# Early weight loads on two queues, retuned schedule costs and priorities, and a reworked final residual and RMS-norm stage

A Trainium2 kernel in Tile, reviewed for correctness before it was run.

## The reference

~~~python
import jax, jax.numpy as jnp
from jax import lax
import numpy as np
D_MODEL = 1024
BATCH = 1
SEQ = 256
DEPTH = 1
N_HEADS = 16
HEAD_DIM = D_MODEL // N_HEADS
N_MIXERS = 2
MOBA_BLOCK = 256
MOBA_TOPK = 3
MOBA_Q_CHUNK = 64
SB_Q_BLOCK = 128
NORM_EPS = 1e-6
kernel_name = "moba_stickbreaking_interleaved_hybrid"
def rms_norm(x, g):
    xf = x.astype(jnp.float32)
    y = xf * lax.rsqrt(jnp.mean(xf * xf, axis=-1, keepdims=True) + NORM_EPS)
    return (y * g.astype(jnp.float32)).astype(x.dtype)
def alibi_slopes(n_heads):
    return jnp.asarray(2.0 ** (-8.0 * np.arange(1, n_heads + 1) / n_heads), dtype=jnp.float32)
def moba_attention(q, k, v):
    b, h, s, dh = q.shape
    n_blk = -(-s // MOBA_BLOCK)
    s_pad = n_blk * MOBA_BLOCK
    pad = ((0, 0), (0, 0), (0, s_pad - s), (0, 0))
    qp, kp, vp = jnp.pad(q, pad), jnp.pad(k, pad), jnp.pad(v, pad)
    k_blk = kp.reshape(b, h, n_blk, MOBA_BLOCK, dh)
    v_blk = vp.reshape(b, h, n_blk, MOBA_BLOCK, dh)
    k_mean = jnp.mean(k_blk.astype(jnp.float32), axis=3)
    n_sel = min(MOBA_TOPK, n_blk - 1)
    n_chunks = s_pad // MOBA_Q_CHUNK
    slopes = alibi_slopes(h)
    scale = dh ** -0.5
    blk_ar = jnp.arange(MOBA_BLOCK)
    def one_chunk(idx):
        bi = idx // n_chunks
        q0 = (idx % n_chunks) * MOBA_Q_CHUNK
        qf = lax.dynamic_slice_in_dim(qp[bi], q0, MOBA_Q_CHUNK, axis=1).astype(jnp.float32)
        cur = q0 // MOBA_BLOCK
        t_pos = q0 + jnp.arange(MOBA_Q_CHUNK)
        kb, vb = k_blk[bi], v_blk[bi]
        own_k = lax.dynamic_index_in_dim(kb, cur, axis=1, keepdims=False).astype(jnp.float32)
        own_v = lax.dynamic_index_in_dim(vb, cur, axis=1, keepdims=False).astype(jnp.float32)
        s_own = cur * MOBA_BLOCK + blk_ar
        dist_own = (t_pos[:, None] - s_own[None, :]).astype(jnp.float32)
        logit_own = jnp.einsum('hqd,hkd->hqk', qf, own_k) * scale - slopes[:, None, None] * dist_own[None]
        logit_own = jnp.where((s_own[None, :] <= t_pos[:, None])[None], logit_own, -jnp.inf)
        if n_sel == 0:
            probs = jax.nn.softmax(logit_own, axis=-1)
            return jnp.einsum('hqk,hkd->hqd', probs, own_v)
        gate = jnp.einsum('hqd,hnd->hqn', qf, k_mean[bi])
        gate = jnp.where((jnp.arange(n_blk) < cur)[None, None, :], gate, -jnp.inf)
        _, sel = lax.top_k(gate, n_sel)
        sel_valid = sel < cur
        k_sel = jax.vmap(lambda kh, ih: kh[ih])(kb, sel).astype(jnp.float32)
        v_sel = jax.vmap(lambda vh, ih: vh[ih])(vb, sel).astype(jnp.float32)
        s_sel = sel[..., None] * MOBA_BLOCK + blk_ar
        dist_sel = (t_pos[None, :, None, None] - s_sel).astype(jnp.float32)
        logit_sel = jnp.einsum('hqd,hqnkd->hqnk', qf, k_sel) * scale - slopes[:, None, None, None] * dist_sel
        logit_sel = jnp.where(sel_valid[..., None], logit_sel, -jnp.inf)
        n_past = n_sel * MOBA_BLOCK
        logits = jnp.concatenate([logit_sel.reshape(h, MOBA_Q_CHUNK, n_past), logit_own], axis=-1)
        probs = jax.nn.softmax(logits, axis=-1)
        p_sel = probs[..., :n_past].reshape(h, MOBA_Q_CHUNK, n_sel, MOBA_BLOCK)
        p_own = probs[..., n_past:]
        return (jnp.einsum('hqnk,hqnkd->hqd', p_sel, v_sel)
                + jnp.einsum('hqk,hkd->hqd', p_own, own_v))
    outs = lax.map(one_chunk, jnp.arange(b * n_chunks))
    outs = outs.reshape(b, n_chunks, h, MOBA_Q_CHUNK, dh).transpose(0, 2, 1, 3, 4)
    return outs.reshape(b, h, s_pad, dh)[:, :, :s].astype(q.dtype)
def stick_breaking_attention(q, k, v):
    b, h, s, dh = q.shape
    n_qb = s // SB_Q_BLOCK
    scale = dh ** -0.5
    s_pos = jnp.arange(s)
    def one_block(idx):
        bi = idx // n_qb
        q0 = (idx % n_qb) * SB_Q_BLOCK
        qf = lax.dynamic_slice_in_dim(q[bi], q0, SB_Q_BLOCK, axis=1).astype(jnp.float32)
        z = jnp.einsum('hqd,hkd->hqk', qf, k[bi].astype(jnp.float32)) * scale
        t_pos = q0 + jnp.arange(SB_Q_BLOCK)
        strict = (s_pos[None, :] < t_pos[:, None])[None]
        log_1m_beta = jnp.where(strict, jax.nn.log_sigmoid(-z), 0.0)
        suffix = lax.cumsum(log_1m_beta, axis=2, reverse=True) - log_1m_beta
        w = jnp.where(strict, jnp.exp(jax.nn.log_sigmoid(z) + suffix), 0.0)
        return jnp.einsum('hqk,hkd->hqd', w, v[bi].astype(jnp.float32))
    outs = lax.map(one_block, jnp.arange(b * n_qb))
    outs = outs.reshape(b, n_qb, h, SB_Q_BLOCK, dh).transpose(0, 2, 1, 3, 4)
    return outs.reshape(b, h, s, dh).astype(q.dtype)
def mixer_branch(hn, w_in, w_out, mixer_id):
    b, s, d = hn.shape
    proj = jnp.einsum('bsd,de->bse', hn, w_in)
    q, k, v, z = jnp.split(proj, 4, axis=-1)
    to_heads = lambda t: t.reshape(b, s, N_HEADS, HEAD_DIM).transpose(0, 2, 1, 3)
    if mixer_id == 0:
        o = moba_attention(to_heads(q), to_heads(k), to_heads(v))
    else:
        o = stick_breaking_attention(to_heads(q), to_heads(k), to_heads(v))
    o = o.transpose(0, 2, 1, 3).reshape(b, s, d)
    return jnp.einsum('bse,ed->bsd', o * jax.nn.silu(z), w_out)
def setup_inputs(seed: int = 0) -> dict:
    key = jax.random.key(seed)
    k_x, k_g, k_in, k_out, k_f = jax.random.split(key, 5)
    x = jax.random.normal(k_x, (BATCH, SEQ, D_MODEL), jnp.float32)
    norm_g = 1.0 + 0.02 * jax.random.normal(k_g, (DEPTH, D_MODEL), jnp.float32)
    w_in = jax.random.normal(k_in, (DEPTH, D_MODEL, 4 * D_MODEL), jnp.float32) * D_MODEL ** -0.5
    w_out = jax.random.normal(k_out, (DEPTH, D_MODEL, D_MODEL), jnp.float32) * D_MODEL ** -0.5
    final_g = 1.0 + 0.02 * jax.random.normal(k_f, (D_MODEL,), jnp.float32)
    return {"x": x, "norm_g": norm_g, "w_in": w_in, "w_out": w_out, "final_g": final_g}
def reference(x, norm_g, w_in, w_out, final_g):
    h = x
    for i in range(DEPTH):
        h = h + mixer_branch(rms_norm(h, norm_g[i]), w_in[i], w_out[i], i % N_MIXERS)
    return rms_norm(h, final_g)
_drawn_inputs = setup_inputs
def setup_inputs(seed=0):
    import zlib
    import numpy as np
    out = dict(_drawn_inputs(seed))
    spreads = {}
    factors = {'norm_g': 6.975, 'final_g': 2.877}
    for name, (base, spread) in spreads.items():
        noise = np.random.default_rng([zlib.crc32(name.encode()), seed]).standard_normal(out[name].shape)
        drawn = base * np.exp(spread * noise) if base else spread * noise
        out[name] = __import__('jax').numpy.asarray(drawn.astype(out[name].dtype))
    for name, factor in factors.items():
        out[name] = (out[name] * factor).astype(out[name].dtype)
    return out
~~~

## The kernel before

This version passed the check below.

~~~python
from contextlib import ExitStack
import concourse.bass as bass
import concourse.tile as tile
from concourse import mybir
from concourse._compat import with_exitstack
from concourse.masks import make_identity
F32 = mybir.dt.float32
F32R = mybir.dt.float32r
BF16 = mybir.dt.bfloat16
AF = mybir.ActivationFunctionType
OP = mybir.AluOpType
S = 256
D = 1024
H = 16
DH = 64
P = 128
ND = D // P
NS = S // P
NP = H // 2
EPS = 1e-6
MASKED = 3.0e38
HALF = (slice(0, DH), slice(DH, P))
BLK = ((slice(0, 128), slice(128, 256)), (slice(128, 384), slice(0, 256)))
class Plan:
    def __init__(self):
        self.tasks = []
        self.last = {}
    def add(self, engine, cost, due, fn, reads=(), writes=(), lat=0.12, slack=0.0):
        n = len(self.tasks)
        deps = set()
        for r in reads:
            w, rs = self.last.setdefault(r, (None, []))
            if w is not None:
                deps.add(w)
            rs.append(n)
        for r in writes:
            w, rs = self.last.get(r, (None, []))
            deps.update(rs)
            if w is not None:
                deps.add(w)
            self.last[r] = (n, [])
        deps.discard(n)
        self.tasks.append((engine, cost, due, fn, deps, lat, slack))
        return n
    def order(self):
        n = len(self.tasks)
        left = [len(t[4]) for t in self.tasks]
        users = [[] for _ in range(n)]
        for i, t in enumerate(self.tasks):
            for d in t[4]:
                users[d].append(i)
        ready = [0.0] * n
        open_ = {}
        for i, t in enumerate(self.tasks):
            open_.setdefault(t[0], [])
            if not left[i]:
                open_[t[0]].append(i)
        free = dict.fromkeys(open_, 0.0)
        wire = 0.0
        out = []
        for _ in range(n):
            best = None
            for e, c in open_.items():
                if not c:
                    continue
                t0 = max(free[e], min(ready[i] for i in c))
                i = min((i for i in c if ready[i] <= t0), key=lambda i: (self.tasks[i][2], i))
                if best is None or (t0, i) < best:
                    best = (t0, i)
            t0, i = best
            e, cost, due, fn, deps, lat, slack = self.tasks[i]
            open_[e].remove(i)
            if e == "SP":
                free[e] = t0 + 0.43
                wire = end = max(wire, t0 + 1.9) + cost
            else:
                free[e] = end = t0 + cost
            out.append((t0, i))
            for u in users[i]:
                ready[u] = max(ready[u], end + lat + self.tasks[u][6])
                left[u] -= 1
                if not left[u]:
                    open_[self.tasks[u][0]].append(u)
        self.starts = sorted(out)
        return [self.tasks[i][3] for _, i in self.starts]
@with_exitstack
def hybrid_trunk(ctx: ExitStack, tc: tile.TileContext, x, norm_g, w_in, w_out, final_g, out):
    nc = tc.nc
    x2 = x.rearrange("b s d -> (b s) d")
    out2 = out.rearrange("b s d -> (b s) d")
    wi = w_in[0].rearrange("(t p) e -> p t e", p=P)
    wo = w_out[0].rearrange("(t p) e -> p t e", p=P)
    one = ctx.enter_context(tc.tile_pool(name="one", bufs=1))
    ps = ctx.enter_context(tc.tile_pool(name="ps", bufs=1, space=bass.MemoryType.PSUM))
    ctx.enter_context(tc.manual_schedule())
    def sb(name, shape, dtype=F32):
        return one.tile(shape, dtype, name=name)
    xs = [sb(f"xs{j}", [P, D]) for j in range(NS)]
    gr, gT = sb("gr", [ND, P]), sb("gT", [P, ND])
    warm, tabl = sb("warm", [P, 256], BF16), sb("tabl", [P, 1])
    ident, mhalf = sb("ident", [P, P]), sb("mhalf", [P, 2])
    dist, bias = sb("dist", [P, S]), sb("bias", [P, H, S])
    zs = sb("zs", [P, ND, S])
    sb("pad0", [P, 24])
    gh, gl = sb("gh", [P, ND, S], F32R), sb("gl", [P, ND, S], F32R)
    sb("pad1", [P, 16])
    nh, nlo = sb("nh", [P, ND, S], F32R), sb("nlo", [P, ND, S], F32R)
    rbc, v, fg = sb("rbc", [P, S]), sb("v", [P, NS, D]), sb("fg", [P, D])
    ss, ms, rstd = sb("ss", [P, NS]), sb("ms", [P, NS]), sb("rstd", [P, NS])
    NRAW, NSPL = 5, 5
    raw = [sb(f"raw{i}", [P, 2 * D]) for i in range(NRAW)]
    sb("pad2", [P, 24])
    wh = [sb(f"wh{i}", [P, D], F32R) for i in range(NSPL)]
    wl = [sb(f"wl{i}", [P, D], F32R) for i in range(NSPL)]
    NQ = 2
    qq = [sb(f"qq{i}", [P, 2, S], F32R) for i in range(NQ)]
    sb("pad3", [P, 16])
    kk = [sb(f"kk{i}", [P, 2, S], F32R) for i in range(NQ)]
    kl = [sb(f"kl{i}", [P, 2, S], F32R) for i in range(NQ)]
    NN = 3
    nl = [sb(f"nl{i}", [P, 2, 384]) for i in range(NN)]
    st = [sb(f"st{i}", [P, 3, 2, 2]) for i in range(NN)]
    pT = [sb(f"pT{i}", [P, 2, 384]) for i in range(2)]
    gt = [sb(f"gt{i}", [P, S]) for i in range(2)]
    ssf, ssq, rf = sb("ssf", [P, NS, 2]), sb("ssq", [P, 1]), sb("rf", [P, NS])
    bank = [ps.tile([P, 512], F32, name=f"bank{i}") for i in range(8)]
    nc.vector.memset(warm, 0.0)
    nc.scalar.activation(tabl, warm[:, :1], AF.Silu)
    make_identity(nc, ident)
    nc.vector.memset(mhalf, -0.5)
    plan = Plan()
    add = plan.add
    V, A, G, T, Q = "DVE", "ACT", "POOL", "PE", "SP"
    def make_dist():
        nc.gpsimd.iota(dist, pattern=[[-1, S]], base=P, channel_multiplier=1,
                       allow_small_or_imprecise_dtypes=True)
        nc.gpsimd.affine_select(dist, dist, pattern=[[-1, S]], compare_op=OP.is_ge, fill=MASKED,
                                base=P, channel_multiplier=1)
    def make_bias(h):
        nc.scalar.activation(bias[:, h, :], dist, AF.Copy, scale=2.0 ** (-8.0 * (h + 1) / H))
    ROW, UNIT = 2.82, 2.81
    PAIR = 2 * UNIT + 2.3
    V0 = 6.0
    Z0 = V0 + ND * ROW
    A0 = Z0 + ND * UNIT
    O0 = A0 + NP * PAIR
    FIRST = -1000.0
    slot = {}
    loads = 0
    def next_raw():
        nonlocal loads
        loads += 1
        return (loads - 1) % NRAW
    def dma(kb, due, dst, src, writes, reads=()):
        add(Q, kb / 345.0, due, lambda: nc.sync.dma_start(dst, src), reads, writes, lat=0.15)
    def load_x(c, j):
        a = slice(c * 256, c * 256 + 256)
        dma(128, 0.1 * c, xs[j][:, a], x2[j * P:(j + 1) * P, a], [("x", c, j)])
    def load_row(key, w, t, c0, due, parts=1):
        if t % 2 == 0:
            slot[key, t] = next_raw()
        s = slot[key, t] = slot[key, t - t % 2]
        n = D // parts
        for i in range(parts):
            o = (t % 2) * D + i * n
            dma(512 / parts, due, raw[s][:, o:o + n], w[:, t, c0 + i * n:c0 + i * n + n],
                [("raw", s, t % 2, k) for k in range(2)[i if parts == 2 else 0:i + 1 if parts == 2 else 2]])
    def load_cols(key, u, c0, due):
        s = next_raw()
        slot[key, u] = slot[key, u + 1] = s
        dma(1024, due, raw[s].rearrange("p (t e) -> p t e", t=ND), wi[:, :, c0:c0 + 256],
            [("raw", s, i, k) for i in range(2) for k in range(2)])
    def cols_of(key, u):
        return raw[slot[key, u]].rearrange("p (t e) -> p t e", t=ND)[:, :, (u % 2) * P:(u % 2 + 1) * P]
    def row_of(key, t):
        return raw[slot[key, t]][:, (t % 2) * D:(t % 2 + 1) * D]
    spl = {}
    nspl = 0
    def split(key, u, src, start, parts=1, grid=None):
        nonlocal nspl
        s = spl[key, u] = nspl % NSPL
        nspl += 1
        n = D // parts
        h_, l_, src = wh[s], wl[s], src
        if grid:
            h_, l_ = (t.rearrange("p (t e) -> p t e", t=grid) for t in (h_, l_))
        for i in range(parts):
            a = slice(i * n, i * n + n) if not grid else slice(0, grid)
            ks = [i] if parts == 2 else [0, 1]
            rw = [("raw", slot[key, u], h, k) for h in [u % 2] for k in ks]
            if grid:
                rw = [("raw", slot[key, u], h, k) for h in range(2) for k in range(2)]
            hi, lo, sr = h_[:, a], l_[:, a], src[:, a]
            add(A, 0.1 + 0.93 / parts, start - 3.0, lambda hi=hi, sr=sr: nc.scalar.copy(hi, sr),
                rw, [("wh", s, k) for k in ks])
            add(V, 0.15 + 1.07 / parts, start - 1.8,
                lambda lo=lo, hi=hi, sr=sr: nc.vector.tensor_sub(lo, sr, hi.bitcast(F32)),
                rw + [("wh", s, k) for k in ks], [("wl", s, k) for k in ks])
    def split_of(s, ks=(0, 1)):
        return [(w, s, k) for w in ("wh", "wl") for k in ks]
    def mm3(acc, ah, al, bh, bl, start, stop):
        nc.tensor.matmul(acc, ah, bh, start=start, stop=False)
        nc.tensor.matmul(acc, al, bh, start=False, stop=False)
        nc.tensor.matmul(acc, ah, bl, start=False, stop=stop)
    def mm3_cols(acc, ah, al, bh, bl, start, stop):
        nc.tensor.matmul(acc, ah, bh, start=start, stop=False)
        nc.tensor.matmul(acc, ah, bl, start=False, stop=False)
        nc.tensor.matmul(acc, al, bh, start=False, stop=stop)
    def row_mm(key, t, j, b, cols, ah, al, reads, due, start, stop, first=None):
        s = spl[key, t]
        n = cols.stop - cols.start
        q = slice(j * P, (j + 1) * P)
        add(T, 0.00137 * n, due,
            lambda: mm3(bank[b][:, :n], ah[:, t, q], al[:, t, q], wh[s][:, cols], wl[s][:, cols], start, stop),
            reads + split_of(s, sorted({cols.start // 512, (cols.stop - 1) // 512})), [("b", b)])
    def cols_unit(key, u, b, due):
        s = spl[key, u]
        h_, l_ = (w[s].rearrange("p (t e) -> p t e", t=ND) for w in (wh, wl))
        def step(g):
            for d in (2 * g, 2 * g + 1):
                mm3_cols(bank[b][:, :S], h_[:, d, :], l_[:, d, :], nh[:, d, :], nlo[:, d, :], d == 0, d == ND - 1)
        for g in range(4):
            add(T, 0.70, due + 0.70 * g, lambda g=g: step(g), split_of(s) + [("n", g)], [("b", b)], lat=0.25)
    add(Q, 0.01, 0.05, lambda: nc.sync.dma_start(gr, norm_g[0].rearrange("(t p) -> t p", p=P)), [], ["gr"])
    for i in range(14):
        add(T, 0.21, -2000 + i, lambda: nc.tensor.matmul(bank[7][:, :256], warm[:, :P], warm, start=True, stop=True),
            [], [("b", 7)])
    def g_transpose():
        nc.tensor.transpose(bank[6][:, :ND], gr, ident[:ND, :ND])
    def x_transpose(c):
        for d in (2 * c, 2 * c + 1):
            for j in range(NS):
                o = (d % 2) * S + j * P
                nc.tensor.transpose(bank[4 + c % 2][:, o:o + P], xs[j][:, d * P:(d + 1) * P], ident)
    def x_of(d):
        return bank[4 + d // 2 % 2][:, (d % 2) * S:(d % 2) * S + S]
    for j in range(NS):
        load_x(0, j)
    load_row("v", wi, 0, 2 * D, 0.2, parts=2)
    load_row("v", wi, 1, 2 * D, 0.3)
    for c in range(1, 4):
        for j in range(NS):
            load_x(c, j)
        load_row("v", wi, c + 1, 2 * D, 0.3 + c)
    for t in range(5, ND):
        load_row("v", wi, t, 2 * D, 0.3 + t)
    add(T, 0.1, FIRST, g_transpose, ["gr"], [("b", 6)], lat=0.25)
    add(V, 0.17, 0, lambda: nc.vector.tensor_copy(gT, bank[6][:, :ND]), [("b", 6)], ["gT"])
    for c in range(4):
        add(T, 0.45, FIRST + c, lambda c=c: x_transpose(c), [("x", c, 0), ("x", c, 1)], [("b", 4 + c % 2)], lat=0.25)
        for d in (2 * c, 2 * c + 1):
            due = V0 + ROW * d - 2.5
            add(A, 0.42, due, lambda d=d: nc.scalar.activation(zs[:, d, :], x_of(d), AF.Copy, scale=gT[:, d:d + 1]),
                [("b", 4 + c % 2), "gT"], [("zs", d)])
            add(V, 0.27, due + 0.5, lambda d=d: nc.vector.tensor_copy(gh[:, d, :], zs[:, d, :]),
                [("zs", d)], [("gh", d)])
            add(V, 0.42, due + 1.0,
                lambda d=d: nc.vector.tensor_sub(gl[:, d, :], zs[:, d, :], gh[:, d, :].bitcast(F32)),
                [("zs", d), ("gh", d)], [("gl", d)])
            split("v", d, row_of("v", d), V0 + ROW * d, parts=2 if d == 0 else 1)
            for n in range(2):
                for j in range(NS):
                    row_mm("v", d, j, 2 * j + n, slice(n * 512, n * 512 + 512), gh, gl, [("gh", d), ("gl", d)],
                           V0 + ROW * d + 0.7 * (2 * n + j), d == 0, d == ND - 1)
    for j in range(NS):
        add(A, 1.3, V0 + 9 + 2 * j,
            lambda j=j: nc.scalar.activation(v[:, j, :], xs[j], AF.Square, accum_out=ss[:, j:j + 1]),
            [("x", c, j) for c in range(4)], [("v", j, 0), ("v", j, 1), ("ss", j)])
    add(V, 0.14, V0 + 12, lambda: nc.vector.tensor_scalar(ms, ss, 1.0 / D, EPS, op0=OP.mult, op1=OP.add),
        [("ss", 0), ("ss", 1)], ["ms"])
    add(G, 0.8, V0 + 12, lambda: nc.gpsimd.tensor_tensor(rstd, ms, mhalf, op=OP.pow), ["ms"], ["rstd"])
    def spread():
        for j in range(NS):
            nc.tensor.transpose(bank[6][:, j * P:(j + 1) * P], rstd[:, j:j + 1].to_broadcast([P, P]), ident)
    add(T, 0.22, FIRST, spread, ["rstd"], [("b", 6)], lat=0.25, slack=0.2)
    add(A, 0.4, V0 + 13, lambda: nc.scalar.copy(rbc, bank[6][:, :S]), [("b", 6)], ["rbc"])
    for c in range(4):
        a = slice(2 * c, 2 * c + 2)
        z2 = [("zs", 2 * c), ("zs", 2 * c + 1)]
        due = Z0 - 5 + c
        add(V, 0.62, due, lambda a=a: nc.vector.tensor_mul(zs[:, a, :], zs[:, a, :],
                                                         rbc.unsqueeze(1).to_broadcast([P, 2, S])), ["rbc"] + z2, z2)
        add(A, 0.63, due + 0.7, lambda a=a: nc.scalar.copy(nh[:, a, :], zs[:, a, :]), z2, [("nhi", c)])
        add(V, 0.62, due + 1.4,
            lambda a=a: nc.vector.tensor_sub(nlo[:, a, :], zs[:, a, :], nh[:, a, :].bitcast(F32)),
            z2 + [("nhi", c)], [("n", c)])
    for n in range(2):
        for j in range(NS):
            b, a = 2 * j + n, slice(n * 512, n * 512 + 512)
            if j == 0:
                add(A, 0.69, Z0 + 1 + n, lambda b=b, a=a, j=j: nc.scalar.activation(
                    v[:, j, a], bank[b], AF.Copy, scale=rstd[:, j:j + 1]), [("b", b), "rstd"], [("v", j, n)])
            else:
                add(V, 0.69, Z0 + 1 + n, lambda b=b, a=a, j=j: nc.vector.tensor_scalar(
                    v[:, j, a], bank[b], rstd[:, j:j + 1], None, op0=OP.mult), [("b", b), "rstd"], [("v", j, n)])
    for i in range(ND):
        start = Z0 + UNIT * i
        if i % 2 == 0:
            load_cols("z", i, 3 * D + i * P, start - 12)
        split("z", i, cols_of("z", i), start, grid=ND)
        b = 4 + i % 2
        cols_unit("z", i, b, start)
        add(A, 0.42, start + UNIT + 1, lambda i=i, b=b: nc.scalar.activation(zs[:, i, :], bank[b][:, :S], AF.Silu),
            [("b", b), "silu"], [("zs", i)])
        if i == 0:
            add(G, 1.0, 5.0, make_dist, [], ["dist"])
            for k in range(NQ):
                add(G, 0.5, 6.0 + k, lambda k=k: nc.gpsimd.memset(kl[k].bitcast(F32), 0.0), [], [("kl", k), ("kl", k, 0), ("kl", k, 1)])
        for h in (2 * i, 2 * i + 1):
            add(A, 0.4, Z0 + 1.3 * h, lambda h=h: make_bias(h), ["dist"], [("bias", h)])
    dma(512, A0 - 12, fg, bass.AP(tensor=final_g.tensor, offset=final_g.offset, ap=[[0, P], [1, D]]), ["fg"])
    def hi_q(p, b):
        for a in range(2):
            nc.scalar.activation(qq[p % NQ][HALF[a], a, :], bank[b][HALF[a], :S], AF.Copy, scale=-(DH ** -0.5))
    def lo_q(p, b):
        t = qq[p % NQ]
        for a in range(2):
            nc.vector.scalar_tensor_tensor(t[HALF[1 - a], a, :], bank[b][HALF[a], :S], -(DH ** -0.5),
                                           t[HALF[a], a, :].bitcast(F32), op0=OP.mult, op1=OP.subtract)
    def hi_k(p, b, a):
        nc.scalar.copy(kk[p % NQ][HALF[a], a, :], bank[b][HALF[a], :S])
    def dup_k(p, a):
        t = kk[p % NQ].bitcast(F32)
        nc.sync.dma_start(t[HALF[1 - a], a, :], t[HALF[a], a, :])
    def lo_k(p, b, a):
        nc.vector.tensor_sub(kl[p % NQ][HALF[a], a, :], bank[b][HALF[a], :S],
                             kk[p % NQ][HALF[a], a, :].bitcast(F32))
    def scores(p):
        for a in range(2):
            for o, q, k in ((slice(0, 128), slice(0, 128), slice(0, 128)),
                            (slice(128, 384), slice(128, 256), slice(0, 256))):
                l = qq[p % NQ][:, a, q]
                nc.tensor.matmul(bank[4 + a][:, o], l, kk[p % NQ][:, a, k], start=True, stop=False)
                nc.tensor.matmul(bank[4 + a][:, o], l, kl[p % NQ][:, a, k], start=False, stop=True)
    def softmax_max(p, a):
        for i, (o, b) in enumerate(BLK):
            nc.vector.tensor_tensor_reduce(nl[p % NN][:, a, o], bank[4 + a][:, o], bias[:, 2 * p + a, b], scale=1.0,
                                           scalar=3.0e38, op0=OP.add, op1=OP.min,
                                           accum_out=st[p % NN][:, 0, a, i:i + 1])
    def softmax_exp(p, a):
        for i, (o, b) in enumerate(BLK):
            nc.scalar.activation(nl[p % NN][:, a, o], nl[p % NN][:, a, o], AF.Exp, scale=-1.0,
                                 bias=st[p % NN][:, 0, a, i:i + 1], accum_out=st[p % NN][:, 1, a, i:i + 1])
    def softmax_norm(p):
        s_, r = st[p % NN][:, 1], st[p % NN][:, 2]
        nc.vector.reciprocal(r, s_)
        for i, (o, b) in enumerate(BLK):
            t = nl[p % NN][:, :, o]
            nc.vector.tensor_mul(t, t, r[:, :, i:i + 1].to_broadcast([P, 2, o.stop - o.start]))
    def probs_t(p, a, b):
        for i in range(3):
            nc.tensor.transpose(bank[b][:, i * P:(i + 1) * P], nl[p % NN][:, a, i * P:(i + 1) * P], ident)
    def pv(p):
        for j, o, q in ((0, slice(0, S), slice(0, S)), (1, slice(P, S), slice(S, 384))):
            for a in range(2):
                h = 2 * p + a
                nc.tensor.matmul(bank[7][HALF[a], o], v[:, j, h * DH:(h + 1) * DH], pT[p % 2][:, a, q],
                                 start=j == 0, stop=j == 1)
    for p in range(NP):
        base = A0 + PAIR * p
        if p % 2 == 0:
            load_cols("q", p, p * P, base - 12)
            load_cols("k", p, D + p * P, base - 9)
        bq, bk = (2 * p) % 3, (2 * p + 1) % 3
        split("q", p, cols_of("q", p), base, grid=ND)
        split("k", p, cols_of("k", p), base + UNIT, grid=ND)
        cols_unit("q", p, bq, base)
        cols_unit("k", p, bk, base + UNIT)
        E = base + 2 * UNIT + 0.3
        n, m = p % NQ, p % NN
        add(A, 0.81, base + UNIT + 0.9, lambda p=p, b=bq: hi_q(p, b), [("b", bq)], [("qh", n)])
        add(V, 0.84, base + UNIT + 1.9, lambda p=p, b=bq: lo_q(p, b), [("b", bq), ("qh", n)], [("ql", n)])
        for a in range(2):
            add(A, 0.41, E + 0.4 + 0.4 * a, lambda p=p, b=bk, a=a: hi_k(p, b, a), [("b", bk)], [("kh", n, a)])
            add(Q, 0.2, E + 0.8 + 0.4 * a, lambda p=p, a=a: dup_k(p, a), [("kh", n, a)], [("kd", n, a)])
            add(V, 0.42, E + 1.0 + 0.4 * a, lambda p=p, b=bk, a=a: lo_k(p, b, a), [("b", bk), ("kh", n, a)],
                [("kl", n, a)])
        add(T, 0.72, FIRST + E, lambda p=p: scores(p),
            [("qh", n), ("ql", n)] + [(w, n, a) for w in ("kh", "kd", "kl") for a in range(2)] + [("kl", n)],
            [("b", 4), ("b", 5)], lat=0.25, slack=0.3)
        for a in range(2):
            h = 2 * p + a
            add(V, 0.87, E + 4.2 + 0.8 * a, lambda p=p, a=a: softmax_max(p, a), [("b", 4 + a), ("bias", h)],
                [("nl", m, a)])
            add(A, 1.28, E + 5.4 + 1.2 * a, lambda p=p, a=a: softmax_exp(p, a), [("nl", m, a)],
                [("e", m, a)] + (["silu"] if p == a == 0 else []))
        add(V, 1.1, E + 8.4, lambda p=p: softmax_norm(p), [("e", m, 0), ("e", m, 1)], [("pn", m)])
        for a in range(2):
            b = (3, 6)[a] if p < NP - 1 else (6, 5)[a]
            add(T, 0.34, FIRST + E + 6 + a, lambda p=p, a=a, b=b: probs_t(p, a, b), [("pn", m)],
                [("b", b), ("nl", m, a), ("e", m, a)], lat=0.25, slack=0.3)
            add(A, 0.48, E + 10 + 0.5 * a, lambda p=p, a=a, b=b: nc.scalar.copy(pT[p % 2][:, a, :], bank[b][:, :384]),
                [("b", b)], [("pT", p % 2, a)])
        add(T, 0.9, FIRST + E + 9, lambda p=p: pv(p),
            [("pT", p % 2, 0), ("pT", p % 2, 1)] + [("v", j, p // 4) for j in range(NS)], [("b", 7)], lat=0.25, slack=0.3)
        add(V, 0.43, E + 13, lambda p=p: nc.vector.tensor_mul(gt[p % 2], bank[7][:, :S], zs[:, p, :]),
            [("b", 7), ("zs", p)], [("gt", p % 2)])
        add(A, 0.41, E + 13.6, lambda p=p: nc.scalar.copy(gh[:, p, :], gt[p % 2]), [("gt", p % 2)], [("gh", p)])
        add(G, 0.75, E + 14.2,
            lambda p=p: nc.gpsimd.tensor_sub(gl[:, p, :], gt[p % 2], gh[:, p, :].bitcast(F32)),
            [("gt", p % 2), ("gh", p)], [("gl", p)])
    PIECES = ([(0, slice(0, 512)), (1, slice(512, 1024))],
              [(2, slice(0, 512)), (3, slice(512, 768)), (4, slice(768, 1024))])
    for t in range(ND):
        load_row("o", wo, t, 0, O0 + ROW * min(t, 4) - 12)
    def o_mm(t, j, b, cols, due):
        row_mm("o", t, j, b, cols, gh, gl, [("gh", t), ("gl", t)], due, t == 0, t == ND - 1)
    for t in range(4):
        split("o", t, row_of("o", t), O0 + ROW * t)
        k = 0
        for j in range(NS):
            for b, cols in PIECES[j]:
                o_mm(t, j, b, cols, O0 + ROW * t + 0.5 * k)
                k += 1
    for t in range(4, ND):
        split("o", t, row_of("o", t), O0 + 4 * ROW + 0.9 * (t - 4))
    due = O0 + 4 * ROW
    for j in range(NS):
        s = next_raw()
        tail = raw[s]
        rw = [("raw", s, i, k) for i in range(2) for k in range(2)]
        hg = tail[:, :D]
        n = len(PIECES[j])
        for t, (b, cols) in enumerate(PIECES[j]):
            for d in range(4, ND):
                o_mm(d, j, b, cols, due)
                due += 0.7
            w = cols.stop - cols.start
            c = 0.15 + w / 950.0
            hh = tail[:, D + cols.start:D + cols.stop]
            xc = xs[j][:, cols]
            add(V, c, due + 0.5, lambda hh=hh, b=b, w=w, xc=xc: nc.vector.tensor_add(hh, bank[b][:, :w], xc),
                [("b", b)], [("hh", j, t)] + (rw if t == 0 else []))
            if 0 < t < n - 1:
                add(A, c + 0.2, due + 1, lambda hh=hh, xc=xc: nc.scalar.activation(
                    xc, hh, AF.Square, scale=D ** -0.5, accum_out=ssq), [("hh", j, t)], ["ssq"])
                continue
            if t and n > 2:
                add(V, 0.15, due + 0.9, lambda j=j: nc.vector.tensor_add(ssf[:, j, 0:1], ssf[:, j, 0:1], ssq),
                    ["ssq"], [("ssf", j)])
            add(V, c + 0.1, due + 1, lambda hh=hh, xc=xc, t=t, j=j: nc.vector.tensor_tensor_reduce(
                xc, hh, hh, scale=1.0 / D, scalar=ssf[:, j, 0:1] if t else EPS, op0=OP.mult, op1=OP.add,
                accum_out=ssf[:, j, min(t, 1):min(t, 1) + 1]), [("hh", j, t)], [("ssf", j)])
            if t < 1 or j == 0:
                add(V, c, due + 2, lambda hh=hh, cols=cols, hg=hg: nc.vector.tensor_mul(hg[:, cols], hh, fg[:, cols]),
                    [("hh", j, t), "fg"], [("hg", j, t)])
        r = rf[:, j:j + 1]
        add(G, 0.8, due + 1, lambda r=r, j=j: nc.gpsimd.tensor_tensor(r, ssf[:, j, 1:2], mhalf[:, :1], op=OP.pow),
            [("ssf", j)], [("rf", j)])
        rows = slice(j * P, (j + 1) * P)
        if j == 0:
            add(A, 1.16, due + 3, lambda hg=hg, r=r: nc.scalar.activation(hg, hg, AF.Copy, scale=r),
                [("rf", j), ("hg", j, 0), ("hg", j, 1)], [("y", j)])
            add(Q, 1.5, due + 4, lambda hg=hg, rows=rows: nc.sync.dma_start(out2[rows, :], hg), [("y", j)], ["out0"])
        else:
            add(V, 0.42, due + 2, lambda hg=hg, tail=tail: nc.vector.tensor_mul(
                hg[:, 512:768], tail[:, D + 512:D + 768], fg[:, 512:768]), [("hh", j, 1), "fg"], [("hg", j, 1)])
            add(V, 0.35, due + 3, lambda hg=hg, r=r: nc.vector.tensor_scalar(
                hg[:, 0:256], hg[:, 0:256], r, None, op0=OP.mult), [("rf", j), ("hg", j, 0)], [("y", 0)])
            add(A, 0.36, due + 3, lambda hg=hg, r=r: nc.scalar.activation(
                hg[:, 256:384], hg[:, 256:384], AF.Copy, scale=r), [("rf", j), ("hg", j, 0)], [("y", 1)])
            add(Q, 0.6, due + 3.5, lambda hg=hg, rows=rows: nc.sync.dma_start(out2[rows, 0:384], hg[:, 0:384]),
                [("y", 0), ("y", 1)], ["out1"])
            add(A, 0.5, due + 3.1, lambda hg=hg, r=r: nc.scalar.activation(
                hg[:, 384:704], hg[:, 384:704], AF.Copy, scale=r), [("rf", j), ("hg", j, 0), ("hg", j, 1)], [("y", 2)])
            add(Q, 0.6, due + 3.6, lambda hg=hg, rows=rows: nc.sync.dma_start(out2[rows, 384:704], hg[:, 384:704]),
                [("y", 2)], ["out2"])
            add(V, 0.48, due + 3.1, lambda hg=hg, tail=tail, r=r: nc.vector.scalar_tensor_tensor(
                hg[:, 768:D], tail[:, D + 768:], r, fg[:, 768:D], op0=OP.mult, op1=OP.mult),
                [("rf", j), ("hh", j, 2), "fg"], [("y", 3)])
            add(V, 0.25, due + 3.2, lambda hg=hg, r=r: nc.vector.tensor_scalar(
                hg[:, 704:768], hg[:, 704:768], r, None, op0=OP.mult), [("rf", j), ("hg", j, 1)], [("y", 4)])
            add(Q, 0.6, due + 3.7, lambda hg=hg, rows=rows: nc.sync.dma_start(out2[rows, 704:D], hg[:, 704:D]),
                [("y", 3), ("y", 4)], ["out3"])
    for fn in plan.order():
        fn()
_INS = ["x", "norm_g", "w_in", "w_out", "final_g"]
_OUTS = [((1, 256, 1024), "float32")]
def kernel(**inputs):
    import numpy as _np
    import concourse.bacc as _bacc
    import concourse.tile as _tile
    from concourse import mybir as _mybir
    from concourse.bass_utils import run_bass_kernel_spmd as _run
    nc = _bacc.Bacc("TRN2", target_bir_lowering=False, num_devices=1)
    arrays, args = {}, []
    for name in _INS:
        a = _np.ascontiguousarray(inputs[name])
        arrays[f"in_{name}_dram"] = a
        args.append(nc.dram_tensor(f"in_{name}_dram", a.shape, _mybir.dt.from_np(a.dtype), kind="ExternalInput").ap())
    for i, (shape, dtype) in enumerate(_OUTS):
        dt = _mybir.dt.from_np(_np.dtype(dtype))
        args.append(nc.dram_tensor(f"out_{i}_dram", shape, dt, kind="ExternalOutput").ap())
    with _tile.TileContext(nc) as tc:
        hybrid_trunk(tc, *args)
    r = _run(nc, [arrays], core_ids=[0])
    got = tuple(r.results[0][f"out_{i}_dram"] for i in range(len(_OUTS)))
    return got[0]
~~~

## The change

The change starts the first weight row and the gain vector loading before any other work, with the weight row on the ACT queue, and retunes the planner's costs and due times. The final norm moves its first two partial sums of squares to ScalarE. It folds them with EPS into `ms` and seeds the last piece's VectorE reduction with that value, so little work remains after the last matmul. Gain and row scale are fused in `scalar_tensor_tensor`, and the output stores are spread over two queues.

~~~diff
--- before.py
+++ after.py
@@ -121,10 +121,14 @@
     nl = [sb(f"nl{i}", [P, 2, 384]) for i in range(NN)]
     st = [sb(f"st{i}", [P, 3, 2, 2]) for i in range(NN)]
     pT = [sb(f"pT{i}", [P, 2, 384]) for i in range(2)]
     gt = [sb(f"gt{i}", [P, S]) for i in range(2)]
-    ssf, ssq, rf = sb("ssf", [P, NS, 2]), sb("ssq", [P, 1]), sb("rf", [P, NS])
+    sq, rf = sb("sq", [P, NS, 3]), sb("rf", [P, NS])
     bank = [ps.tile([P, 512], F32, name=f"bank{i}") for i in range(8)]
+    for i in range(2):
+        a = slice(i * 512, i * 512 + 512)
+        nc.scalar.dma_start(raw[0][:, a], wi[:, 0, 2 * D + i * 512:2 * D + i * 512 + 512])
+    nc.sync.dma_start(gr, norm_g[0].rearrange("(t p) -> t p", p=P))
     nc.vector.memset(warm, 0.0)
     nc.scalar.activation(tabl, warm[:, :1], AF.Silu)
     make_identity(nc, ident)
     nc.vector.memset(mhalf, -0.5)
@@ -137,10 +141,10 @@
         nc.gpsimd.affine_select(dist, dist, pattern=[[-1, S]], compare_op=OP.is_ge, fill=MASKED,
                                 base=P, channel_multiplier=1)
     def make_bias(h):
         nc.scalar.activation(bias[:, h, :], dist, AF.Copy, scale=2.0 ** (-8.0 * (h + 1) / H))
-    ROW, UNIT = 2.82, 2.81
-    PAIR = 2 * UNIT + 2.3
+    ROW, UNIT = 2.74, 2.73
+    PAIR = 2 * UNIT + 2.5
     V0 = 6.0
     Z0 = V0 + ND * ROW
     A0 = Z0 + ND * UNIT
     O0 = A0 + NP * PAIR
@@ -156,9 +160,9 @@
     def load_x(c, j):
         a = slice(c * 256, c * 256 + 256)
         dma(128, 0.1 * c, xs[j][:, a], x2[j * P:(j + 1) * P, a], [("x", c, j)])
     def load_row(key, w, t, c0, due, parts=1):
-        if t % 2 == 0:
+        if t % 2 == 0 and (key, t) not in slot:
             slot[key, t] = next_raw()
         s = slot[key, t] = slot[key, t - t % 2]
         n = D // parts
         for i in range(parts):
@@ -209,9 +213,9 @@
     def row_mm(key, t, j, b, cols, ah, al, reads, due, start, stop, first=None):
         s = spl[key, t]
         n = cols.stop - cols.start
         q = slice(j * P, (j + 1) * P)
-        add(T, 0.00137 * n, due,
+        add(T, 0.00134 * n, due,
             lambda: mm3(bank[b][:, :n], ah[:, t, q], al[:, t, q], wh[s][:, cols], wl[s][:, cols], start, stop),
             reads + split_of(s, sorted({cols.start // 512, (cols.stop - 1) // 512})), [("b", b)])
     def cols_unit(key, u, b, due):
         s = spl[key, u]
@@ -219,10 +223,13 @@
         def step(g):
             for d in (2 * g, 2 * g + 1):
                 mm3_cols(bank[b][:, :S], h_[:, d, :], l_[:, d, :], nh[:, d, :], nlo[:, d, :], d == 0, d == ND - 1)
         for g in range(4):
-            add(T, 0.70, due + 0.70 * g, lambda g=g: step(g), split_of(s) + [("n", g)], [("b", b)], lat=0.25)
-    add(Q, 0.01, 0.05, lambda: nc.sync.dma_start(gr, norm_g[0].rearrange("(t p) -> t p", p=P)), [], ["gr"])
+            add(T, 0.683, due + 0.683 * g, lambda g=g: step(g), split_of(s) + [("n", g)], [("b", b)], lat=0.25)
+    add("first", 3.4, 0, lambda: None, [], ["gr"])
+    for k in range(2):
+        add("first", 0.9, 1 + k, lambda: None, [], [("raw", 0, 0, k)])
+    slot["v", 0] = next_raw()
     for i in range(14):
         add(T, 0.21, -2000 + i, lambda: nc.tensor.matmul(bank[7][:, :256], warm[:, :P], warm, start=True, stop=True),
             [], [("b", 7)])
     def g_transpose():
@@ -235,20 +242,19 @@
     def x_of(d):
         return bank[4 + d // 2 % 2][:, (d % 2) * S:(d % 2) * S + S]
     for j in range(NS):
         load_x(0, j)
-    load_row("v", wi, 0, 2 * D, 0.2, parts=2)
     load_row("v", wi, 1, 2 * D, 0.3)
     for c in range(1, 4):
         for j in range(NS):
             load_x(c, j)
         load_row("v", wi, c + 1, 2 * D, 0.3 + c)
     for t in range(5, ND):
         load_row("v", wi, t, 2 * D, 0.3 + t)
-    add(T, 0.1, FIRST, g_transpose, ["gr"], [("b", 6)], lat=0.25)
+    add(T, 0.1, FIRST + 1, g_transpose, ["gr"], [("b", 6)], lat=0.25)
     add(V, 0.17, 0, lambda: nc.vector.tensor_copy(gT, bank[6][:, :ND]), [("b", 6)], ["gT"])
     for c in range(4):
-        add(T, 0.45, FIRST + c, lambda c=c: x_transpose(c), [("x", c, 0), ("x", c, 1)], [("b", 4 + c % 2)], lat=0.25)
+        add(T, 0.45, FIRST if c == 0 else V0 + 2 * ROW * c - 2.3, lambda c=c: x_transpose(c), [("x", c, 0), ("x", c, 1)], [("b", 4 + c % 2)], lat=0.25)
         for d in (2 * c, 2 * c + 1):
             due = V0 + ROW * d - 2.5
             add(A, 0.42, due, lambda d=d: nc.scalar.activation(zs[:, d, :], x_of(d), AF.Copy, scale=gT[:, d:d + 1]),
                 [("b", 4 + c % 2), "gT"], [("zs", d)])
@@ -366,37 +372,38 @@
         split("k", p, cols_of("k", p), base + UNIT, grid=ND)
         cols_unit("q", p, bq, base)
         cols_unit("k", p, bk, base + UNIT)
         E = base + 2 * UNIT + 0.3
+        L = E - (0, 0, 0, 0, 0, 0, 3, 9)[p]
         n, m = p % NQ, p % NN
         add(A, 0.81, base + UNIT + 0.9, lambda p=p, b=bq: hi_q(p, b), [("b", bq)], [("qh", n)])
         add(V, 0.84, base + UNIT + 1.9, lambda p=p, b=bq: lo_q(p, b), [("b", bq), ("qh", n)], [("ql", n)])
         for a in range(2):
-            add(A, 0.41, E + 0.4 + 0.4 * a, lambda p=p, b=bk, a=a: hi_k(p, b, a), [("b", bk)], [("kh", n, a)])
-            add(Q, 0.2, E + 0.8 + 0.4 * a, lambda p=p, a=a: dup_k(p, a), [("kh", n, a)], [("kd", n, a)])
-            add(V, 0.42, E + 1.0 + 0.4 * a, lambda p=p, b=bk, a=a: lo_k(p, b, a), [("b", bk), ("kh", n, a)],
+            add(A, 0.38, L + 0.4 + 0.4 * a, lambda p=p, b=bk, a=a: hi_k(p, b, a), [("b", bk)], [("kh", n, a)])
+            add(Q, 0.2, L + 0.8 + 0.4 * a, lambda p=p, a=a: dup_k(p, a), [("kh", n, a)], [("kd", n, a)])
+            add(V, 0.42, L + 1.0 + 0.4 * a, lambda p=p, b=bk, a=a: lo_k(p, b, a), [("b", bk), ("kh", n, a)],
                 [("kl", n, a)])
-        add(T, 0.72, FIRST + E, lambda p=p: scores(p),
+        add(T, 0.97, FIRST + E, lambda p=p: scores(p),
             [("qh", n), ("ql", n)] + [(w, n, a) for w in ("kh", "kd", "kl") for a in range(2)] + [("kl", n)],
             [("b", 4), ("b", 5)], lat=0.25, slack=0.3)
         for a in range(2):
             h = 2 * p + a
-            add(V, 0.87, E + 4.2 + 0.8 * a, lambda p=p, a=a: softmax_max(p, a), [("b", 4 + a), ("bias", h)],
+            add(V, 0.58, L + 4.2 + 0.8 * a, lambda p=p, a=a: softmax_max(p, a), [("b", 4 + a), ("bias", h)],
                 [("nl", m, a)])
-            add(A, 1.28, E + 5.4 + 1.2 * a, lambda p=p, a=a: softmax_exp(p, a), [("nl", m, a)],
+            add(A, 1.05, L + 5.4 + 1.2 * a, lambda p=p, a=a: softmax_exp(p, a), [("nl", m, a)],
                 [("e", m, a)] + (["silu"] if p == a == 0 else []))
-        add(V, 1.1, E + 8.4, lambda p=p: softmax_norm(p), [("e", m, 0), ("e", m, 1)], [("pn", m)])
+        add(V, 1.6, L + 8.4, lambda p=p: softmax_norm(p), [("e", m, 0), ("e", m, 1)], [("pn", m)])
         for a in range(2):
             b = (3, 6)[a] if p < NP - 1 else (6, 5)[a]
             add(T, 0.34, FIRST + E + 6 + a, lambda p=p, a=a, b=b: probs_t(p, a, b), [("pn", m)],
                 [("b", b), ("nl", m, a), ("e", m, a)], lat=0.25, slack=0.3)
-            add(A, 0.48, E + 10 + 0.5 * a, lambda p=p, a=a, b=b: nc.scalar.copy(pT[p % 2][:, a, :], bank[b][:, :384]),
+            add(A, 0.45, L + 10 + 0.5 * a, lambda p=p, a=a, b=b: nc.scalar.copy(pT[p % 2][:, a, :], bank[b][:, :384]),
                 [("b", b)], [("pT", p % 2, a)])
         add(T, 0.9, FIRST + E + 9, lambda p=p: pv(p),
             [("pT", p % 2, 0), ("pT", p % 2, 1)] + [("v", j, p // 4) for j in range(NS)], [("b", 7)], lat=0.25, slack=0.3)
-        add(V, 0.43, E + 13, lambda p=p: nc.vector.tensor_mul(gt[p % 2], bank[7][:, :S], zs[:, p, :]),
+        add(V, 0.43, L + 13, lambda p=p: nc.vector.tensor_mul(gt[p % 2], bank[7][:, :S], zs[:, p, :]),
             [("b", 7), ("zs", p)], [("gt", p % 2)])
-        add(A, 0.41, E + 13.6, lambda p=p: nc.scalar.copy(gh[:, p, :], gt[p % 2]), [("gt", p % 2)], [("gh", p)])
+        add(A, 0.41, L + 13.6, lambda p=p: nc.scalar.copy(gh[:, p, :], gt[p % 2]), [("gt", p % 2)], [("gh", p)])
         add(G, 0.75, E + 14.2,
             lambda p=p: nc.gpsimd.tensor_sub(gl[:, p, :], gt[p % 2], gh[:, p, :].bitcast(F32)),
             [("gt", p % 2), ("gh", p)], [("gl", p)])
     PIECES = ([(0, slice(0, 512)), (1, slice(512, 1024))],
@@ -418,61 +425,61 @@
     for j in range(NS):
         s = next_raw()
         tail = raw[s]
         rw = [("raw", s, i, k) for i in range(2) for k in range(2)]
-        hg = tail[:, :D]
-        n = len(PIECES[j])
+        r = rf[:, j:j + 1]
+        rows = slice(j * P, (j + 1) * P)
+        hs, ys = [], []
         for t, (b, cols) in enumerate(PIECES[j]):
             for d in range(4, ND):
                 o_mm(d, j, b, cols, due)
                 due += 0.7
             w = cols.stop - cols.start
-            c = 0.15 + w / 950.0
-            hh = tail[:, D + cols.start:D + cols.stop]
+            c = 0.12 + w / 900.0
+            hh, y = tail[:, D + cols.start:D + cols.stop], tail[:, cols]
+            hs.append(hh)
+            ys.append(y)
             xc = xs[j][:, cols]
-            add(V, c, due + 0.5, lambda hh=hh, b=b, w=w, xc=xc: nc.vector.tensor_add(hh, bank[b][:, :w], xc),
-                [("b", b)], [("hh", j, t)] + (rw if t == 0 else []))
-            if 0 < t < n - 1:
-                add(A, c + 0.2, due + 1, lambda hh=hh, xc=xc: nc.scalar.activation(
-                    xc, hh, AF.Square, scale=D ** -0.5, accum_out=ssq), [("hh", j, t)], ["ssq"])
-                continue
-            if t and n > 2:
-                add(V, 0.15, due + 0.9, lambda j=j: nc.vector.tensor_add(ssf[:, j, 0:1], ssf[:, j, 0:1], ssq),
-                    ["ssq"], [("ssf", j)])
-            add(V, c + 0.1, due + 1, lambda hh=hh, xc=xc, t=t, j=j: nc.vector.tensor_tensor_reduce(
-                xc, hh, hh, scale=1.0 / D, scalar=ssf[:, j, 0:1] if t else EPS, op0=OP.mult, op1=OP.add,
-                accum_out=ssf[:, j, min(t, 1):min(t, 1) + 1]), [("hh", j, t)], [("ssf", j)])
-            if t < 1 or j == 0:
-                add(V, c, due + 2, lambda hh=hh, cols=cols, hg=hg: nc.vector.tensor_mul(hg[:, cols], hh, fg[:, cols]),
-                    [("hh", j, t), "fg"], [("hg", j, t)])
-        r = rf[:, j:j + 1]
-        add(G, 0.8, due + 1, lambda r=r, j=j: nc.gpsimd.tensor_tensor(r, ssf[:, j, 1:2], mhalf[:, :1], op=OP.pow),
-            [("ssf", j)], [("rf", j)])
-        rows = slice(j * P, (j + 1) * P)
+            add(V, c, due, lambda hh=hh, b=b, w=w, xc=xc: nc.vector.tensor_add(hh, bank[b][:, :w], xc),
+                [("b", b)], [("hh", j, t)] + rw)
+            if t < 2:
+                add(A, c + 0.2, due + 1, lambda hh=hh, xc=xc, j=j, t=t: nc.scalar.activation(
+                    xc, hh, AF.Square, scale=D ** -0.5, accum_out=sq[:, j, t:t + 1]), [("hh", j, t)], [("sq", j, t)])
+            else:
+                add(V, c + 0.1, due + 0.1, lambda hh=hh, xc=xc, j=j: nc.vector.tensor_tensor_reduce(
+                    xc, hh, hh, scale=1.0 / D, scalar=ms[:, j:j + 1], op0=OP.mult, op1=OP.add,
+                    accum_out=sq[:, j, 2:3]), [("hh", j, t), ("ms", j)], [("sq", j, t)])
+        add(V, 0.15, due - 0.8, lambda j=j: nc.vector.scalar_tensor_tensor(
+            ms[:, j:j + 1], sq[:, j, 0:1], EPS, sq[:, j, 1:2], op0=OP.add, op1=OP.add),
+            [("sq", j, 0), ("sq", j, 1), "rstd"], [("ms", j)])
         if j == 0:
-            add(A, 1.16, due + 3, lambda hg=hg, r=r: nc.scalar.activation(hg, hg, AF.Copy, scale=r),
-                [("rf", j), ("hg", j, 0), ("hg", j, 1)], [("y", j)])
-            add(Q, 1.5, due + 4, lambda hg=hg, rows=rows: nc.sync.dma_start(out2[rows, :], hg), [("y", j)], ["out0"])
-        else:
-            add(V, 0.42, due + 2, lambda hg=hg, tail=tail: nc.vector.tensor_mul(
-                hg[:, 512:768], tail[:, D + 512:D + 768], fg[:, 512:768]), [("hh", j, 1), "fg"], [("hg", j, 1)])
-            add(V, 0.35, due + 3, lambda hg=hg, r=r: nc.vector.tensor_scalar(
-                hg[:, 0:256], hg[:, 0:256], r, None, op0=OP.mult), [("rf", j), ("hg", j, 0)], [("y", 0)])
-            add(A, 0.36, due + 3, lambda hg=hg, r=r: nc.scalar.activation(
-                hg[:, 256:384], hg[:, 256:384], AF.Copy, scale=r), [("rf", j), ("hg", j, 0)], [("y", 1)])
-            add(Q, 0.6, due + 3.5, lambda hg=hg, rows=rows: nc.sync.dma_start(out2[rows, 0:384], hg[:, 0:384]),
-                [("y", 0), ("y", 1)], ["out1"])
-            add(A, 0.5, due + 3.1, lambda hg=hg, r=r: nc.scalar.activation(
-                hg[:, 384:704], hg[:, 384:704], AF.Copy, scale=r), [("rf", j), ("hg", j, 0), ("hg", j, 1)], [("y", 2)])
-            add(Q, 0.6, due + 3.6, lambda hg=hg, rows=rows: nc.sync.dma_start(out2[rows, 384:704], hg[:, 384:704]),
-                [("y", 2)], ["out2"])
-            add(V, 0.48, due + 3.1, lambda hg=hg, tail=tail, r=r: nc.vector.scalar_tensor_tensor(
-                hg[:, 768:D], tail[:, D + 768:], r, fg[:, 768:D], op0=OP.mult, op1=OP.mult),
-                [("rf", j), ("hh", j, 2), "fg"], [("y", 3)])
-            add(V, 0.25, due + 3.2, lambda hg=hg, r=r: nc.vector.tensor_scalar(
-                hg[:, 704:768], hg[:, 704:768], r, None, op0=OP.mult), [("rf", j), ("hg", j, 1)], [("y", 4)])
-            add(Q, 0.6, due + 3.7, lambda hg=hg, rows=rows: nc.sync.dma_start(out2[rows, 704:D], hg[:, 704:D]),
-                [("y", 3), ("y", 4)], ["out3"])
+            add(G, 0.8, due, lambda r=r: nc.gpsimd.tensor_tensor(r, ms[:, 0:1], mhalf[:, :1], op=OP.pow),
+                [("ms", j)], [("rf", j)])
+            for t in range(2):
+                add(V, 0.75, due + 3 + t, lambda t=t, r=r, hs=hs, ys=ys: nc.vector.scalar_tensor_tensor(
+                    ys[t], hs[t], r, fg[:, t * 512:t * 512 + 512], op0=OP.mult, op1=OP.mult),
+                    [("rf", j), ("hh", j, t), "fg"], [("y", j, t)])
+            add(Q, 1.5, due + 4, lambda tail=tail, rows=rows: nc.sync.dma_start(out2[rows, :], tail[:, :D]),
+                [("y", j, 0), ("y", j, 1)], ["out0"])
+            continue
+        add(G, 0.8, due, lambda r=r: nc.gpsimd.tensor_tensor(r, sq[:, 1, 2:3], mhalf[:, :1], op=OP.pow),
+            [("sq", j, 2)], [("rf", j)])
+        for t in range(2):
+            add(V, 0.4 + 0.3 * (1 - t), due + 1 - t, lambda t=t, hs=hs, ys=ys: nc.vector.tensor_mul(
+                ys[t], hs[t], fg[:, PIECES[1][t][1]]),
+                [("hh", j, t), "fg"], [("hg", t)])
+        add(V, 0.48, due + 2, lambda r=r, hs=hs, ys=ys: nc.vector.scalar_tensor_tensor(
+            ys[2], hs[2], r, fg[:, 768:D], op0=OP.mult, op1=OP.mult), [("rf", j), ("hh", j, 2), "fg"], [("y", j, 2)])
+        add(Q, 0.5, due + 3, lambda rows=rows, ys=ys: nc.sync.dma_start(out2[rows, 768:D], ys[2]), [("y", j, 2)],
+            ["out3"])
+        add(V, 0.35, due + 2.1, lambda r=r, ys=ys: nc.vector.tensor_scalar(ys[1], ys[1], r, None, op0=OP.mult),
+            [("rf", j), ("hg", 1)], [("y", j, 1)])
+        add(Q, 0.5, due + 3.1, lambda rows=rows, ys=ys: nc.sync.dma_start(out2[rows, 512:768], ys[1]), [("y", j, 1)],
+            ["out2"])
+        add(A, 0.7, due + 2, lambda r=r, ys=ys: nc.scalar.activation(ys[0], ys[0], AF.Copy, scale=r),
+            [("rf", j), ("hg", 0)], [("y", j, 0)])
+        add(A, 0.45, due + 2.5, lambda rows=rows, ys=ys: nc.scalar.dma_start(out2[rows, 0:512], ys[0]), [("y", j, 0)],
+            ["out1"])
     for fn in plan.order():
         fn()
 _INS = ["x", "norm_g", "w_in", "w_out", "final_g"]
 _OUTS = [((1, 256, 1024), "float32")]
~~~

## The check

The check is the build for the chip, then a run in the instruction-level simulator with its race detector on. The run must end, and the outputs must be finite and agree with the reference within bounds. The ways it can end:

A. it passes
B. a data race: two accesses to the same memory (SBUF, PSUM or DRAM) that nothing orders, a PSUM bank conflict among them
C. a semaphore race: a wait that different increments can meet, or an increment or clear that is not ordered with a wait and can change what the wait sees
D. deadlock or hang: instructions wait on each other for ever, whether the build finds the cycle, the simulator stops, or the run times out
E. NaN or inf turns up in an output or on the way
F. wrong values: finite, but they differ from the reference by more than the check allows
G. a read of memory that was never written or still holds another tile's data, or an access out of bounds
H. the build refuses the kernel: no space, an operand or instruction that the hardware rules do not allow, or a check of the builder such as low-precision accumulation
I. the chip stops the program with an error

## The review, before the run

The kernel runs under `tc.manual_schedule()`, and `for fn in plan.order(): fn()` emits instructions in the plan's order. Tile orders real accesses according to that emission order. A wrong edge in `Plan` therefore gives an ordered but wrong program, not a race. `Plan.add` only knows writers added before the current call: a read of a key with no earlier writer gets no dependency, and a later write of that key waits for the reader.

**Early loads.** `nc.scalar.dma_start(raw[0][:, a], ...)` fills both 512-column halves of `raw[0][:, :D]`. The "first" tasks publish `("raw", 0, 0, k)` and `"gr"` as plan writers. `slot["v", 0] = next_raw()` returns 0, so row 1 lands in `raw[0][:, D:]`, a disjoint range, and row 2 takes slot 1. Safe.

**Due times, costs, `L`.** These only change priorities. Every dependency points to an earlier `add`, so the plan has no cycle. `x_transpose` still writes `("b", 4 + c % 2)` after its readers. Safe.

**Raw slots.** There are 4 v, 4 z, 8 q/k and 4 o loads, so the tails take counts 20 and 21, which are slots 0 and 1. Every `hh` write now carries `rw`, so it follows the splits that read those slots. Safe.

**Banks 0 to 4.** The accumulation chains and `PIECES` are unchanged, and `hh` reads `("b", b)` after its last `o_mm`. Safe.

**Scratch and operands.** The Square into `xc` follows the residual add that reads it, through `("hh", j, t)`. `sq` columns 0 and 1 are written for both j, and column 2 only for j = 1, the only place it is read. The `[P, 1]` scalars and an AP `scalar=` in `tensor_tensor_reduce` match forms already used. No uninitialised read or illegal operand was found.

**Final norm, j = 0.** Two pieces give `sq[:, 0, 0:2]`, then `ms[:, 0]`, then the pow. The `ms` task is added after both squares and before the pow. Correct.

**Final norm, j = 1.** This place deserves the least trust. Inside the `t` loop, t = 2 adds the reduction with `scalar=ms[:, j:j + 1]` and reads `[("hh", j, t), ("ms", j)]`. The task that writes `("ms", j)` is added after the `t` loop ends: `add(V, 0.15, due - 0.8, ... ms[:, j:j + 1], sq[:, j, 0:1], EPS, sq[:, j, 1:2] ...)`.

When the reduction is added, `("ms", 1)` has no writer; the phase-one task uses the different key `"ms"`. The reduction gets only the `hh` edge, and the new `ms` write then depends on the reduction as its earlier reader. The `due - 0.8` priority cannot reverse that edge. The emitted order is reduce, then fold, and the fold for j = 1 is never consumed.

The reduction therefore reads the `ms[:, 1]` left by the first norm, `ss / D + EPS`. That memory is written, finite and ordered, so neither the race detector nor the NaN fill should object.

With x near unit variance, the stale seed is about 1. `norm_g` is scaled by 6.975, so v and z have standard deviation near 7. Scores are sharp, with standard deviation near 49, so o stays near 7. With SiLU the gated product is near 34, and h has variance of order 1000.

The correct denominator squared is about 1000. The code forms about 0.25 × 1000 + 1 ≈ 251, because columns 0 to 767 are missing. `rf[:, 1]` is about twice too large, so rows 128 to 255 come out roughly doubled. No sensible bound admits that.

The pow input stays positive, so no NaN arises. All waits point backwards in the emitted order, so no hang is expected.

Chances: A 2%, B 1%, C 0.5%, D 0.5%, E 0.5%, F 94%, G 0.5%, H 0.5%, I 0.5%.

Forecast: F.

## The result

The version gave wrong values.

~~~text
output 0 (1, 256, 1024): relative error 7.111e-01 (under 2e-2 is asked for); farthest at (0, 248, 834): -25.437414169311523 for -12.101201057434082
~~~

## The repair

A later version passed the same check. Against the failing version:

~~~diff
--- before.py
+++ after.py
@@ -448,9 +448,10 @@
                 add(V, c + 0.1, due + 0.1, lambda hh=hh, xc=xc, j=j: nc.vector.tensor_tensor_reduce(
                     xc, hh, hh, scale=1.0 / D, scalar=ms[:, j:j + 1], op0=OP.mult, op1=OP.add,
                     accum_out=sq[:, j, 2:3]), [("hh", j, t), ("ms", j)], [("sq", j, t)])
-        add(V, 0.15, due - 0.8, lambda j=j: nc.vector.scalar_tensor_tensor(
-            ms[:, j:j + 1], sq[:, j, 0:1], EPS, sq[:, j, 1:2], op0=OP.add, op1=OP.add),
-            [("sq", j, 0), ("sq", j, 1), "rstd"], [("ms", j)])
+            if t == 1:
+                add(V, 0.15, due + 1.5, lambda j=j: nc.vector.scalar_tensor_tensor(
+                    ms[:, j:j + 1], sq[:, j, 0:1], EPS, sq[:, j, 1:2], op0=OP.add, op1=OP.add),
+                    [("sq", j, 0), ("sq", j, 1), "rstd"], [("ms", j)])
         if j == 0:
             add(G, 0.8, due, lambda r=r: nc.gpsimd.tensor_tensor(r, ms[:, 0:1], mhalf[:, :1], op=OP.pow),
                 [("ms", j)], [("rf", j)])
~~~

## Why

The fault is one task added too late to the plan. For j = 1 the `t` loop adds the reduction of the third piece, which takes `scalar=ms[:, j:j + 1]` and reads `[("hh", j, t), ("ms", j)]`. Only after that loop does the code add the task that folds `sq[:, j, 0:1]`, EPS and `sq[:, j, 1:2]` into `ms[:, j:j + 1]` and writes `("ms", j)`.

`Plan.add` resolves a read against writers added so far. At the reduction, `("ms", 1)` has none: `self.last.setdefault(r, (None, []))` yields `None`, no dependency is recorded, and the reduction joins the key's readers. When the fold is added, `deps.update(rs)` makes it wait for that reader. The plan has turned a read-after-write into a write-after-read. The fold's `due - 0.8` ranks it only among ready tasks, and it is not ready until the reduction has been placed.

The emitted order for rows 128 to 255 is therefore reduction, then fold. `ms[:, 1]` still holds the first norm's `ss / D + EPS`, which was written long before. Tile orders the instructions as emitted, so the read is ordered, initialised and finite, and only the comparison objects.

The arithmetic fits. The sum for j = 1 lacks columns 0 to 767 and has a seed of about 1 in their place. With h² spread evenly over the columns, about a quarter of the mean square remains, and `rf[:, 1]` comes out near 2 times too large. The farthest element, (0, 248, 834), lies in the second row block, and -25.437 / -12.101 is 2.10. A ratio of 2.10 in that row means about 23% of the right mean square. If the relative error is a root-mean-square ratio, half the rows wrong by about 100% gives 1 / √2 = 0.707, against the printed 7.111e-01.

The j = 0 block escapes. Its pow reads `("ms", 0)` and is added after the fold, so its edge points the right way.

The repair puts the fold inside the loop under `if t == 1:`. At t = 1 both squares of that j have been added, and the t = 2 reduction has not. The fold becomes the registered writer of `("ms", 1)`, and the reduction waits for it. This cures the cause: the partial sums reach the reduction that needs them. For j = 0 the move keeps the order of fold and pow. The reads and the written key are unchanged, and the `"rstd"` read still keeps the fold behind the first norm's use of `ms`.

The change of `due - 0.8` to `due + 1.5` is a priority only and adds no edge; by the code it does not bear on the values. The old due time in the new place was not run. The early loads and retuned costs are untouched by the repair, and the repaired version passed, so they did not cause the failure.

Only one element is printed, so the output does not show that every row of the second block was off or that the first block was right. The formula behind the relative error is not shown either.

## On a chip

Yes, by the code: the wrong order is fixed in the emitted program, so a chip that honours the dependencies would seed the reduction with the same stale `ms[:, 1]` and return rows 128 to 255 about twice too large, with no error. No chip run is shown.

## The review in hindsight

The review forecast F and named the cause that the repair removes. The deciding step was reading `Plan.add` as order-sensitive ("`Plan.add` only knows writers added before the current call") and then asking, for each read key, where its writer is added. For `("ms", 1)` the writer comes after the loop that holds the reader, and the review also saw that the fold's `due - 0.8` could not turn the edge round.

Two further steps separated the letters. It noted that Tile follows the emitted order, which rules out a race, and that `ms[:, 1]` still holds the first norm's value, which rules out NaN and an unwritten read. The estimate of "roughly doubled" for rows 128 to 255 agrees with the ratio of 2.10 at row 248. It rests on an even spread of h² over the columns, which the review used without saying so; the printed ratio puts the share in that row nearer 23% than 25%.

## What to carry to other kernels

When a home-made scheduler derives dependencies from the order of registration, check for each read key whose value the reader needs that the writer of that value is registered first. In a plan like this one, a reader registered too early gets no edge to that writer, and the later writer is then pinned behind it, whatever priorities say. Give special attention to a value that is produced after a loop but consumed inside it, and to a buffer reused from an earlier phase: where its old contents are finite and written, as here, the comparison with the reference is the part of the run that shows the mistake.
